# Encoder layer: mLSTM, latent attention, gated merge, feed-forward, gated embedding

A Trainium2 kernel in Tile, and a series of changes to it. Each change is traced through the code, then its result is given.

The kernel runs two groups of 512 tokens with 1024 channels, held as eight 128-partition tiles per group. Most fp32 matmul operands are split into an F32R `hi` and a `lo`, and TensorE adds three products of them in PSUM, while ScalarE, VectorE and GpSimd do the activations, norms and sums. The mLSTM heads, then the attention heads, store their results in DRAM tiles (`hzd`, `ozd`), and the merge projections and the feed-forward layer use `Seven`, which forms a 2 by 2 block product from seven products over operands made by `Ops` or `Loaded`. Every SBUF and PSUM tile comes from a tagged pool with a fixed number of slots, and Tile derives the waits from the accesses. The `dma` helper also keeps its transfers in program order while `queued[0]` is True, which `chain` sets.

## The inputs

The reference program's inputs, by name, type and shape:

~~~text
x_prompt: float32 [1, 512, 1024]
x_sample: float32 [1, 512, 1024]
p_prompt: float32 [1, 1, 512, 256]
p_sample: float32 [1, 1, 512, 256]
g_mix: float32 [1, 1024]
w_in: float32 [1, 1024, 5712]
b_gate: float32 [1, 16]
conv_w: float32 [1, 5, 1024]
g_mhead: float32 [1, 1024]
w_mo: float32 [1, 1024, 1024]
g_q: float32 [1, 256]
w_uq: float32 [1, 256, 1536]
g_kv: float32 [1, 256]
w_ukv: float32 [1, 256, 2048]
w_ao: float32 [1, 1024, 1024]
w_out: float32 [1, 1024, 1024]
g_ffn: float32 [1, 1024]
w_gate: float32 [1, 1024, 2816]
w_up: float32 [1, 1024, 2816]
w_down: float32 [1, 2816, 1024]
w_ple: float32 [1, 256, 1024]
w_ple_gate: float32 [1, 1024, 1024]
g_final: float32 [1024]
~~~

## The kernel

This version passes the check below. Parts that the changes do not touch are left out, as marked.

~~~python
from contextlib import ExitStack
import concourse.bass as bass
import concourse.tile as tile
from concourse import mybir
from concourse._compat import with_exitstack
F32 = mybir.dt.float32
F32R = mybir.dt.float32r
I32 = mybir.dt.int32
AF = mybir.ActivationFunctionType
ALU = mybir.AluOpType
PSUM = bass.MemoryType.PSUM
DRAM = bass.MemoryType.DRAM
P = 128
T = 512
NB = T // P
G = 2
D = 1024
KD = D // P
MH = 4
AH = 8
FF = 2816
NF = FF // P
EPS = 1e-6
NEG = -1.0e30
MAGIC = 0x5F3759DF
FF_PARTS = [8, 8, 6]
COLS = dict(
# ... lines 28 to 30 left out
NCOL = 80
# ... lines 32 to 51 left out
FWD_OFF = [0, 4, 7, 9]
BWD_OFF = [0, 1, 3, 6]
@with_exitstack
def encoder_kernel(ctx: ExitStack, tc: tile.TileContext, a):
# ... lines 56 to 58 left out
        def __init__(self, e):
            self.e = e
# ... lines 61 to 64 left out
            def call(*args, **kw):
                r = f(*args, **kw)
                tc.keep_in_program_order(r)
                return r
            return call
    V, S, E, GP = (Engine(e) for e in (nc.vector, nc.scalar, nc.tensor, nc.gpsimd))
    queued = [False]
    def dma(out, in_):
        r = nc.sync.dma_start(out, in_)
        if queued[0]:
            tc.keep_in_program_order(r)
    cp = ctx.enter_context(tc.tile_pool(name="const", bufs=1))
    sm = ctx.enter_context(tc.tile_pool(name="sm", bufs=1))
    dr = ctx.enter_context(tc.tile_pool(name="dr", bufs=1, space=DRAM))
    ids = [0]
    def nm(s):
        ids[0] += 1
        return f"{s}_{ids[0]}"
    class Slots:
        def __init__(self, name, side=None, **bufs):
            self.ctx = ExitStack()
            self.pool = self.ctx.enter_context(tc.tile_pool(name=name, bufs=1, side=side, reuse_waits="tile"))
            self.bufs = bufs
        def __call__(self, tag, n, dt=F32, shape=(P, T)):
            return self.pool.tile(list(shape), dt, name=nm(n), tag=tag, bufs=self.bufs[tag])
        def close(self):
            self.ctx.close()
    WP = Slots("WP", wst=2, whi=2, wlo=2)
    EV = Slots("EV", ch=2, bk=2)
    class Banks:
        def __init__(self, name, bufs, tags):
            self.ctx = ExitStack()
            self.pool = self.ctx.enter_context(tc.tile_pool(name=name, bufs=1, space=PSUM, reuse_waits="tile"))
            self.bufs = bufs
            self.tags = {n: t for t, ns in tags.items() for n in ns.split()}
        def __call__(self, n):
            t = self.tags[n]
            return self.pool.tile([P, T], F32, name=nm(n), tag=t, bufs=self.bufs[t])
    pb = [None]
    def banks(name, bufs, **tags):
        if pb[0]:
            pb[0].ctx.close()
        pb[0] = Banks(name, bufs, tags) if name else None
    def bank(n="mm"):
        return pb[0](n)
    banks("P1", dict(mm=2, sc=2, tp=2, bc=2), mm="mm", sc="sT nm", tp="ssc tpc vtp ht", bc="bc bd rbc")
    cols = cp.tile([P, NCOL], F32, name="cols")
    dma(cols, a["cols"])
    ident = cp.tile([P, P], F32, name="ident")
    def col(name, i=0):
        o = COLS[name][0] + i
        return cols[:, o : o + 1]
    one = cp.tile([P, 1], F32, name="one")
    GP.memset(one, 1.0)
    onesr = cp.tile([P, P], F32R, name="onesr")
    GP.tensor_copy(out=onesr, in_=one.to_broadcast([P, P]))
    ones = onesr.bitcast(F32)
    rcol = [cp.tile([P, 2 * NB], F32, name=f"rcol{g}") for g in range(G)]
    hg = cp.tile([P, 8], F32, name="hg")
    V.tensor_scalar(out=hg, in0=cols[:, 24:32], scalar1=0.5, scalar2=None, op0=ALU.mult)
    def lo_of(out, src, hi, e=V):
        e.tensor_tensor(out=out, in0=src, in1=hi.bitcast(F32), op=ALU.subtract)
# ... lines 127 to 132 left out
    def weight(src):
        n = src.shape[-1]
        st = WP("wst", "wst", F32, (P, 1024))
        dma(st[:, :n], src)
        hi = WP("whi", "whi", F32R, (P, 1024))
        S.copy(hi[:, :n], st[:, :n])
        lo = WP("wlo", "wlo", F32R, (P, 1024))
        lo_of(lo[:, :n], st[:, :n], hi[:, :n])
        return hi, lo
    last_mm = [None]
    def proj1(w, x, nk=KD, off=0, bn="mm", tok=slice(0, T), mid=None):
        whi, wlo = w
        bk = bank(bn)[:, tok]
        for k in range(nk):
            c = slice(off + k * P, off + (k + 1) * P)
            if mid and k == nk - 3:
                mid()
            hi, lo = (v[:, tok] for v in x[k])
            E.matmul(bk, whi[:, c], hi, start=k == 0, stop=False)
            E.matmul(bk, whi[:, c], lo, start=False, stop=False)
            last_mm[0] = E.matmul(bk, wlo[:, c], hi, start=False, stop=k == nk - 1)
        return bk
    def w8(name):
        return weight(a["w8"][W8[name]])
    def rsqrt(src, n, scale):
        w = 8 if n <= 8 else 32
        def tl(k, dt=F32, bufs=2):
            return sm.tile([P, w], dt, name=nm(k), tag=f"{k}{w}", bufs=1 if w != 8 or k in ("ri", "ru", "rv") else bufs)[:, :n]
# ... lines 161 to 187 left out
    def spread(r, diag, b0=0, nb=NB):
        rh = sm.tile([P, 8], F32R, name=nm("rh"), tag="rh", bufs=2)[:, 0 : 2 * nb]
        V.tensor_copy(out=rh, in_=r)
        rl = sm.tile([P, 8], F32, name=nm("rl"), tag="rl", bufs=2)[:, 0 : 2 * nb]
# ... lines 192 to 211 left out
    def rstd_bank(sqs, n, sl, keep=None, b0=0, nb=NB):
        pc = bank("ssc")
        sumsq(pc, sqs, b0, nb)
        r = rsqrt(pc[:, 0 : 2 * nb], 2 * nb, 1.0 / n)
        if keep is not None:
            V.tensor_copy(out=keep, in_=r)
        return spread(r, lambda: sl("tr", "diag", F32R), b0, nb)
    class SumSq:
        def __init__(self, sl, tag):
            self.sl, self.tag, self.sq = sl, tag, []
        def add(self, src, keep=False, tok=slice(0, T)):
            q = self.sl(self.tag, "sq")
            S.activation(out=q[:, tok], in_=src[:, tok], func=AF.Square)
            if self.sq and not keep:
                V.tensor_tensor(out=self.sq[0][:, tok], in0=self.sq[0][:, tok], in1=q[:, tok], op=ALU.add)
            else:
                self.sq.append(q)
        def rstd_bank(self, n, b0=0, nb=NB):
            return rstd_bank(self.sq, n, self.sl, None, b0, nb)
    def gsplit(src, gcol, sl, tag, n):
        hi = sl(tag, n + "h", F32R)
        S.activation(out=hi, in_=src, func=AF.Copy, scale=gcol)
        lo = sl(tag, n + "l", F32R)
        V.scalar_tensor_tensor(out=lo, in0=src, scalar=gcol, in1=hi.bitcast(F32), op0=ALU.mult, op1=ALU.subtract)
        return hi, lo
    LAT = Slots("LAT", "right", raw=8)
    H = Slots("H", h=32, rs=2)
    MC = Slots("MC", sel=2)
    X0 = Slots("X0", x=16, raw=2, tr=15)
    R = Slots("R", "right", r=12, tr=2)
    h, rs1 = [], []
    xs = [[X0("x", "x") for _ in range(KD)] for _ in range(G)]
    def split_x(g):
        h.append([gsplit(xs[g][k], col("g_mix", k), H, "h", "h") for k in range(KD)])
    def norm_x(g):
        q = xs[g]
        for k in range(KD):
            if k in (2, 5):
                GP.tensor_tensor(out=q[k], in0=q[k], in1=q[k], op=ALU.mult)
            else:
                S.activation(out=q[k], in_=q[k], func=AF.Square)
        for i, j, e in ((2, 5, GP), (0, 1, V), (3, 4, GP), (6, 7, V), (0, 3, V), (2, 6, V), (0, 2, V)):
            e.tensor_tensor(out=q[i], in0=q[i], in1=q[j], op=ALU.add)
        t = H("rs", "rs1")
        S.copy(t, rstd_bank(q[:1], D, X0, rcol[g]))
        rs1.append(t)
    for k in range(KD):
        dma(xs[0][k], a["x0"][k])
        if k == 0:
            wg = w8("gate")
    dma(ident, a["ident"])
    def raw(bk, sl=LAT):
        t = sl("raw", "raw")
        S.copy(t, bk)
        return t
    early = {}
    split_x(0)
    early["gate", 0] = raw(proj1(wg, h[0]), X0)
    wq = w8("cq0")
    for k in range(KD):
        dma(xs[1][k], a["x1"][k])
    early["cq0", 0] = raw(proj1(wq, h[0]))
    split_x(1)
    early["gate", 1] = raw(proj1(wg, h[1]), X0)
    early["cq0", 1] = raw(proj1(wq, h[1]))
    norm_x(0)
    norm_x(1)
    def hproj(w, g, out, bk=None):
        V.tensor_tensor(out=out, in0=rs1[g], in1=proj1(w, h[g]) if bk is None else bk, op=ALU.mult)
        return out
    gsd = [dr.tile([64, T], F32, name=f"gsd{g}") for g in range(G)]
    rid = [dr.tile([16, T], F32, name=f"rid{i}") for i in range(2)]
    lfd = dr.tile([16, T], F32, name="lfd")
    for g in range(G):
        s = EV("ch", "gsb")
        V.tensor_tensor(out=s, in0=early["gate", g], in1=rs1[g], op=ALU.mult)
        S.activation(out=s, in_=s, func=AF.Identity, bias=col("b_gate"))
        for d in range(2):
            for i in range(2):
                lo = 64 + 32 * i + 4 * d
                dma(rid[i][8 * d + 4 * g : 8 * d + 4 * g + 4], s[lo : lo + 4])
        dma(gsd[g], s[0:64])
    for n in ("cq1", "ckv0", "ckv1"):
        w = w8(n)
        for g in range(G):
            early[n, g] = raw(proj1(w, h[g]))
    X0.close()
    nmr = MC.pool.tile([P, T], F32R, name="nmr")
    mcols = [MC.pool.tile([P, 5, NB, 2, 4], F32, name=f"mcols{g}") for g in range(G)]
    identr = MC.pool.tile([P, P], F32R, name="identr")
    V.tensor_copy(out=identr, in_=ident)
    aug = MC.pool.tile([P, 2, NB, 2], F32, name="aug")
    GP.memset(aug, 0.0)
    GP.memset(aug[:, 0, :, 0:1], 1.0)
    esel = MC.pool.tile([P, 64], F32, name="esel")
    dma(esel, a["esel"])
    masks = []
    for d in range(2):
        st = R("tr", "mst")
        dma(st[:, 0:P], a["mask"][d])
        m = MC.pool.tile([P, P], F32R, name=f"mask{d}")
        V.tensor_copy(out=m, in_=st[:, 0:P])
        masks.append(m)
    def row(n):
        return R("r", n)[0:64]
    def dense(n):
        return R.pool.tile([P, 64], F32, name=n)
    lf, u, z, q = dense("lf"), dense("u"), dense("z"), dense("q")
    dma(lf, rid[1].rearrange("r (c t) -> (r c) t", c=8))
    V.scalar_tensor_tensor(out=u, in0=lf, scalar=-1.0, in1=lf, op0=ALU.mult, op1=ALU.min)
    S.activation(out=u, in_=u, func=AF.Exp)
    V.tensor_scalar(out=z, in0=u, scalar1=2.0, scalar2=None, op0=ALU.add)
    V.reciprocal(out=z, in_=z)
# ... lines 325 to 331 left out
    V.scalar_tensor_tensor(out=lf, in0=q, scalar=-2.0, in1=lf, op0=ALU.mult, op1=ALU.add)
    dma(lfd.rearrange("r (c t) -> (r c) t", c=8), lf)
    ri_n = row("rin")
    rf_n = row("rfn")
    for t, r in ((ri_n, rid[0]), (rf_n, lfd)):
        GP.memset(t, 0.0)
        for d in range(2):
            dma(t[32 * d : 32 * d + 8], r[8 * d : 8 * d + 8])
    def flip(dst, src):
        V.tensor_copy(out=dst[0:32], in_=src[0:32])
        V.tensor_copy(out=dst[32:64], in_=src[32:64, ::-1])
    ri = row("ri")
    rf = row("rf")
# ... lines 345 to 351 left out
    A = [row(f"A{d}") for d in range(NB)]
    V.tensor_tensor(out=A[0], in0=ri, in1=b, op=ALU.subtract)
    M = row("M")
    mprev = sm.tile([64, 4], F32, name="mprev")
# ... lines 356 to 396 left out
    hzd = [[dr.tile([P, T], F32, name=f"hzd{g}_{c}") for c in range(8)] for g in range(G)]
    mst = [None] * MH
    def mlstm_proj(hd):
# ... lines 400 to 419 left out
        for g in range(G):
# ... lines 421 to 434 left out
            for i in range(NB):
                src = bks[i // 2][:, 256 * (i % 2) : 256 * (i % 2) + 256]
                hi_, lo_ = (v2[n][:, i, 0:256] for n in range(2))
                sc = rcol[g][:, 2 * i : 2 * i + 1]
                S.activation(out=hi_, in_=src, func=AF.Copy, scale=sc)
                V.scalar_tensor_tensor(
                    out=lo_, in0=src, scalar=sc, in1=hi_.bitcast(F32), op0=ALU.mult, op1=ALU.subtract
# ... lines 442 to 444 left out
        for g in range(G):
            (qh, ql), (kh, kl) = qk[g]
            st = []
            for j in range(NB):
                c = slice(j * P, (j + 1) * P)
                bk = bank("sT")
                E.matmul(bk, kh[:, c], qh, start=True, stop=False)
                E.matmul(bk, kh[:, c], ql, start=False, stop=False)
                E.matmul(bk, kl[:, c], qh, start=False, stop=True)
                s = M1("S", "st")
                S.activation(out=s, in_=bk, func=AF.Copy, scale=0.25 * P**-0.5)
                st.append(s)
            sts.append(st)
        to = [[None] * 2 for _ in range(G)]
        for c in range(2):
            w = w8(f"o{2 * hd + c}")
            for g in range(G):
                to[g][c] = hproj(w, g, M1("to", "to"))
                S.activation(out=to[g][c], in_=to[g][c], func=AF.Tanh, scale=0.5)
                hc = hg[:, 2 * hd + c : 2 * hd + c + 1]
                S.activation(out=to[g][c], in_=to[g][c], func=AF.Identity, scale=hc, bias=hc)
        mst[hd] = (sts, va, to)
    def mlstm_chain(hd, g):
        sts, va, to = mst[hd]
        st = sts[g]
        hm = M2("hm", "hm", F32, (P, NB, 256))
        ssq = sm.tile([P, NB], F32, name=nm("ssm"), tag="ssm", bufs=2)
        dn = sm.tile([P, 2 * NB], F32, name=nm("dn"), tag="dn", bufs=2)
        rc = sm.tile([P, 2 * NB], F32, name=nm("rc"), tag="rc", bufs=2)
        for d in range(2):
            sel = MC("sel", "sel", F32R, (P, P))
            rw = 32 * d + 4 * g + hd
            GP.tensor_copy(out=sel, in_=esel[:, rw : rw + 1].to_broadcast([P, P]))
            b0 = bank("bc")
            E.matmul(b0, sel, nmr, start=True, stop=True)
            b1 = bank("bd")
            E.matmul(b1, sel, nmr, start=True, stop=False)
            E.matmul(
                b1.rearrange("p (a b) -> p a b", a=NB), identr, masks[d][:, None, :].to_broadcast([P, NB, P]),
                start=False, stop=True,
            )
            w = M2("w", "w", F32, (P, 10 * P))
# ... lines 487 to 489 left out
            for j in range(NB):
                blocks = range(j, NB) if d == 0 else range(0, j + 1)
                for n, i in enumerate(blocks):
                    src = b1 if i == j else b0
                    S.activation(
                        out=w[:, (offs[j] + n) * P : (offs[j] + n + 1) * P],
                        in_=src[:, i * P : (i + 1) * P],
                        func=AF.Exp,
                        bias=mcols[g][:, abs(i - j), j, d, hd : hd + 1],
                    )
                lo_i, hi_i = blocks[0], blocks[-1] + 1
# ... lines 501 to 504 left out
            for i in range(NB):
# ... lines 506 to 516 left out
                e = NB * d + i
                S.activation(out=dn[:, e : e + 1], in_=bk[:, 256:257], func=AF.Abs)
                V.tensor_scalar(
                    out=dn[:, e : e + 1], in0=dn[:, e : e + 1], scalar1=mcols[g][:, 4, i, d, hd : hd + 1],
# ... lines 521 to 523 left out
                if d == 0:
                    S.activation(out=hm[:, i, :], in_=bk[:, 0:256], func=AF.Copy, scale=rc[:, e : e + 1])
                else:
                    V.scalar_tensor_tensor(
                        out=hm[:, i, :], in0=bk[:, 0:256], scalar=rc[:, e : e + 1], in1=hm[:, i, :],
                        op0=ALU.mult, op1=ALU.add,
                    )
                    S.activation(out=bk[:, 0:256], in_=hm[:, i, :], func=AF.Square, accum_out=ssq[:, i : i + 1])
        rs = rsqrt(ssq, NB, 1.0 / 256)
        for i in range(NB):
            V.tensor_scalar(out=hm[:, i, :], in0=hm[:, i, :], scalar1=rs[:, i : i + 1], scalar2=None, op0=ALU.mult)
        for c in range(2):
            tp = bank("ht")
            for i in range(NB):
                E.transpose(tp[:, i * P : (i + 1) * P], hm[:, i, c * P : (c + 1) * P], ident)
            zt = EV("ch", "hz")
            V.tensor_tensor(out=zt, in0=to[g][c], in1=tp, op=ALU.mult)
            dma(hzd[g][2 * hd + c], zt)
    def lat_norms():
        pairs = [(n, gn, g) for n, gn in (("ckv", "g_kv"), ("cq", "g_q")) for g in range(G)]
        pc = bank("ssc")
        for j, (n, gn, g) in enumerate(pairs):
            sq = [M1("tr", "sq") for _ in range(2)]
            for i in range(2):
                S.activation(out=sq[i], in_=early[f"{n}{i}", g], func=AF.Square)
            GP.tensor_tensor(out=sq[0], in0=sq[0], in1=sq[1], op=ALU.add)
            sumsq(pc[:, 8 * j : 8 * j + 8], sq[:1])
        ro = sm.tile([P, 32], F32, name="ro")
        for j, (n, gn, g) in enumerate(pairs):
            c = slice(8 * j, 8 * j + 8)
            V.tensor_tensor(out=ro[:, c], in0=pc[:, c], in1=rcol[g], op=ALU.mult)
            V.tensor_tensor(out=ro[:, c], in0=ro[:, c], in1=rcol[g], op=ALU.mult)
        r = rsqrt(ro, 32, 1.0 / 256)
        for j, (n, gn, g) in enumerate(pairs):
            c = slice(8 * j, 8 * j + 8)
            V.tensor_tensor(out=r[:, c], in0=r[:, c], in1=rcol[g], op=ALU.mult)
            bc = spread(r[:, c], lambda: M1("tr", "diag", F32R))
            for i in range(2):
                t = early[f"{n}{i}", g]
                V.scalar_tensor_tensor(out=t, in0=t, scalar=col(gn, i), in1=bc, op0=ALU.mult, op1=ALU.mult)
# ... lines 564 to 569 left out
        if hd < MH - 1:
            mlstm_proj(hd + 1)
    tmd = [[dr.tile([P, T], F32, name=f"tmd{g}_{c}") for c in range(KD)] for g in range(G)]
    tad = [[dr.tile([P, T], F32, name=f"tad{g}_{c}") for c in range(KD)] for g in range(G)]
    def merge_gate(name, dst, c):
        w = w8(f"{name}{c}")
        for g in range(G):
            t = hproj(w, g, EV("bk", "tg"))
            S.activation(out=t, in_=t, func=AF.Tanh, scale=0.5)
            dma(dst[g][c], t)
    bulk = [(n, d, c) for c in range(KD) for n, d in (("gm", tmd), ("ga", tad))]
    for _ in range(BULK[0]):
        merge_gate(*bulk.pop(0))
    M2.close()
    M1.close()
    MC.close()
    banks("P2", dict(mm=2, pj=1, sc=2, tp=2, av=1), mm="mm", pj="pj", sc="sc", tp="pt", av="av")
    Q = Slots("Q", tr=3, qkv=12, qst=4, p=3, ph=1, pl=1)
    QL = Slots("QL", lat=16)
# ... lines 589 to 592 left out
    WX = Slots("WX", "right", wst=2, s3=2, wp=1)
    vd = [[dr.tile([NB, P, T], F32, name=f"vd{g}{i}") for i in range(2)] for g in range(G)]
    for half in range(2):
        whi, wlo = weight(a["wv"][half])
        for g in range(G):
            for i in range(NB):
                bk = bank()
                for k in range(2):
                    n = slice(T * k, T * k + T)
                    hi, lo = (x[:, i * P : (i + 1) * P] for x in lat["ckv"][g][k])
                    E.matmul(bk, hi, whi[:, n], start=k == 0, stop=False)
                    E.matmul(bk, lo, whi[:, n], start=False, stop=False)
                    E.matmul(bk, hi, wlo[:, n], start=False, stop=k == 1)
                t = EV(("ch", "bk")[i % 2], "av")
                S.copy(t, bk)
                dma(vd[g][half][i], t)
    ozd = [[dr.tile([P, T], F32, name=f"ozd{g}_{c}") for c in range(AH)] for g in range(G)]
    cos = Q.pool.tile([P, T], F32, name="cos")
    dma(cos, a["cos"])
    sin = Q.pool.tile([P, T], F32, name="sin")
    dma(sin, a["sin"])
    def rope(src, nblk):
        n = 32 * nblk
        r = Q("tr", "rp")
        V.tensor_tensor(out=r[0:n], in0=src[0:n], in1=cos[0:n], op=ALU.mult)
        s = Q("tr", "rs")
        for i in range(nblk):
            o = i ^ 1
            V.tensor_tensor(
                out=s[32 * o : 32 * o + 32], in0=src[32 * i : 32 * i + 32], in1=sin[32 * i : 32 * i + 32], op=ALU.mult
            )
        V.tensor_tensor(out=r[0:n], in0=r[0:n], in1=s[0:n], op=ALU.add)
        return r
    kst = []
    for g in range(G):
        gs = Q("tr", "gs")
        dma(gs[0:64], gsd[g])
        r = rope(gs, 2)
        kh = Q.pool.tile([P, T], F32R, name=f"kh{g}")
        kl = Q.pool.tile([P, T], F32R, name=f"kl{g}")
# ... lines 633 to 636 left out
        kst.append((kh, kl))
    scale = (128 + 64) ** -0.5
    qst = [[None] * 2 for _ in range(G)]
    def attn_proj(hd, g, wa):
        if hd % 2 == 0:
            r = rope(proj1(wa, lat["cq"][g], 2, 0, "pj"), 4)
            st0 = Q("qst", "qs0", F32R)
            st1 = Q("qst", "qs1", F32R)
            S.copy(st0[0:64], r[0:64])
            S.copy(st1[64:128], r[64:128])
            V.tensor_tensor(out=st0[64:128], in0=r[0:64], in1=st0[0:64].bitcast(F32), op=ALU.subtract)
            V.tensor_tensor(out=st1[0:64], in0=r[64:128], in1=st1[64:128].bitcast(F32), op=ALU.subtract)
            qst[g] = [st0, st1]
        qn = split(proj1(wa, lat["cq"][g], 2, 256, "pj"), Q, "qkv", "qn")
        kn = split(proj1(wa, lat["ckv"][g], 2, 512, "pj"), Q, "qkv", "kn")
        vt = Q("tr", "avt")
        c = hd % 4 * P
        dma(vt.rearrange("p (a b) -> p a b", a=NB), vd[g][hd // 4].rearrange("a p c -> p a c")[:, :, c : c + P])
        vn = split(vt, Q, "qkv", "vn", GP)
        return qn, kn, vn, qst[g][hd % 2]
    def attn(hd, g, ops):
        (qh, ql), (nh, nl), (vh, vl), q2 = ops
        kh, kl = kst[g]
        ph = Q("ph", "aph", F32R, (P, NB, T))
        pl = Q("pl", "apl", F32R, (P, NB, T))
        for i in range(NB):
            c = slice(i * P, (i + 1) * P)
            bk = bank("sc")
            E.matmul(bk, qh[:, c], nh, start=True, stop=False)
            E.matmul(bk, qh[:, c], nl, start=False, stop=False)
            E.matmul(bk, ql[:, c], nh, start=False, stop=False)
            E.matmul(bk, q2[:, c], kh, start=False, stop=False)
            E.matmul(bk, q2[:, c], kl, start=False, stop=True)
            mx = sm.tile([P, 4], F32, name=nm("mx"), tag="mx", bufs=4)
            V.tensor_reduce(out=mx[:, 0:1], in_=bk, axis=mybir.AxisListType.X, op=ALU.max)
            V.tensor_scalar(out=mx[:, 1:2], in0=mx[:, 0:1], scalar1=-scale, scalar2=None, op0=ALU.mult)
            p = Q("p", "p")
            S.activation(out=p, in_=bk, func=AF.Exp, bias=mx[:, 1:2], scale=scale, accum_out=mx[:, 2:3])
            V.reciprocal(out=mx[:, 3:4], in_=mx[:, 2:3])
            if i != 1:
                S.activation(out=p, in_=p, func=AF.Copy, scale=mx[:, 3:4])
            else:
                V.tensor_scalar(out=p, in0=p, scalar1=mx[:, 3:4], scalar2=None, op0=ALU.mult)
            tp = bank("pt")
            for j in range(NB):
                E.transpose(tp[:, j * P : (j + 1) * P], p[:, j * P : (j + 1) * P], ident)
            tp3 = tp.rearrange("p (a b) -> p a b", a=NB)
            S.copy(ph[:, :, c], tp3)
            lo_of(pl[:, :, c], tp3, ph[:, :, c])
        ob = bank("av")
        for j in range(NB):
            c = slice(j * P, (j + 1) * P)
            E.matmul(ob, vh[:, c], ph[:, j], start=j == 0, stop=False)
            E.matmul(ob, vl[:, c], ph[:, j], start=False, stop=False)
            E.matmul(ob, vh[:, c], pl[:, j], start=False, stop=j == NB - 1)
        o = EV("ch", "oz")
        S.copy(o, ob)
        dma(ozd[g][hd], o)
    def load(src, sl=EV, tag="bk", n="ld"):
        t = sl(tag, n)
        dma(t, src)
        return t
    late = {}
    NAMES = ("P1", "P2", "P7", "P6", "P5", "Q4", "P3")
    def op(name, n, dt):
        return (H if name in ("P1", "P2", "P7", "P6") else late["OP"])("h", n, dt)
    class Ops:
        def __init__(self, raw, tmp, sums):
            self.raw, self.tmp, self.sums = raw, tmp, sums
            self.r, self.t, self.x = {}, {}, {}
        def get(self, n, k):
            if (n, k) not in self.r:
                self.r[n, k] = self.raw({"a": 0, "b": 1, "c": 0, "d": 1}[n], k + 4 * (n in "cd"))
            return self.r[n, k]
        def part(self, name, k):
            if name in ("P1", "P2", "P3"):
                return self.get({"P1": "a", "P2": "c", "P3": "d"}[name], k)
            add = self.sums(name).tensor_tensor
            if name == "P7":
                t = self.t[k] = self.tmp() or self.get("b", k)
                add(out=t, in0=self.get("b", k), in1=self.get("d", k), op=ALU.subtract)
            elif name == "P6":
                t = self.t[k]
                add(out=t, in0=t, in1=self.get("a", k), op=ALU.subtract)
            elif name == "P5":
                t = self.get("a", k)
                add(out=t, in0=t, in1=self.get("b", k), op=ALU.subtract)
            elif k in self.t:
                t = self.t[k]
                add(out=t, in0=t, in1=self.get("c", k), op=ALU.add)
            else:
                t = self.get("c", k)
                add(out=t, in0=t, in1=self.get("a", k), op=ALU.subtract)
                add(out=t, in0=t, in1=self.get("d", k), op=ALU.subtract)
            return t
        def need(self, name, ks=range(4)):
            x = self.x.setdefault(name, [])
            for k in ks:
                if len(x) == k:
                    src = self.part(name, k)
                    hi = op(name, "xh", F32R)
                    S.copy(hi, src)
                    lo = op(name, "xl", F32R)
                    lo_of(lo, src, hi)
                    x.append((hi, lo))
    wpn = [0]
    def wpair():
        sl, tag = ((WP, "whi"), (WP, "wlo"), (WX, "wp"), (WP, "whi"), (WP, "wlo"))[wpn[0] % 5]
        wpn[0] += 1
        return sl(tag, "wp", F32R, (P, 1024))
# ... lines 747 to 752 left out
    class Seven:
        def __init__(self, srcs, kh, ops, out):
            n = kh * P
            st = []
            for sl, src in zip((WP, WX), srcs):
                t = sl("wst", "wst", F32, (P, 1024))
                dma(t[:, : 2 * n], src)
                st += [t[:, 0:n], t[:, n : 2 * n]]
            self.st, self.n, self.kh, self.ops, self.out = st, n, kh, ops, out
            self.bk, self.hook = {}, None
        def weights(self, name):
            n, (a11, a12, a21, a22) = self.n, self.st
            if name == "P1":
                src = a11
            elif name == "P2":
                src = a12
            elif name == "P7":
                src = WX("s3", "s3")[:, :n]
                GP.tensor_tensor(out=src, in0=a11, in1=a21, op=ALU.add)
                GP.tensor_tensor(out=a21, in0=a21, in1=a22, op=ALU.add)
            elif name == "P6":
                GP.tensor_tensor(out=a11, in0=a11, in1=a21, op=ALU.add)
                src = a11
            elif name == "P5":
                src = a21
            elif name == "Q4":
                src = a22
            else:
                GP.tensor_tensor(out=a12, in0=a12, in1=a11, op=ALU.add)
                src = a12
            return wsplit(src)
        def product(self, name):
            whi, wlo = self.weights(name)
            b, first = {"P1": ("b1", 1), "P6": ("b1", 0), "P5": ("b1", 0), "P3": ("b1", 0), "P2": ("b0", 1),
                        "P7": ("b2", 1), "Q4": ("b2", 0)}[name]
            if first:
                self.bk[b] = bank(b)
            bk = self.bk[b]
            sk = dict(skip_group_check=True)
            for k in range(self.kh):
                c = slice(k * P, (k + 1) * P)
                hi, lo = self.ops.x[name][k]
                E.matmul(bk, whi[:, c], hi, start=bool(first) and k == 0, stop=False, **sk)
                E.matmul(bk, whi[:, c], lo, start=False, stop=False, **sk)
                E.matmul(bk, wlo[:, c], hi, start=False, stop=k == self.kh - 1, **sk)
            if name == "P3" and self.hook:
                self.hook()
            self.out(name, self.bk)
    def chain(quads, head=False, look=4):
        order = [(0, n) for n in ("P1", "P2", "P7")]
        if head:
            order = [(0, "P1"), (0, "P2"), (1, "P1"), (1, "P2"), (0, "P7"), (0, "P6"), (0, "P5"), (0, "Q4"), (1, "P7"), (0, "P3")]
        for i in range(1 if head else 0, len(quads)):
            for n in ("P6", "+P1", "P5", "+P2", "Q4", "+P7", "P3"):
                if n[0] != "+":
                    order.append((i, n))
                elif i + 1 < len(quads):
                    order.append((i + 1, n[1:]))
        made = {}
        queued[0] = True
        def make(i):
            if i < len(quads) and i not in made:
                made[i] = quads[i][1]()
        for at, (q, n) in enumerate(order):
            for i, m in order[at : at + look + 1]:
                quads[i][0].need(m)
            make(q)
            if n == "P3":
                made[q].hook = lambda q=q: make(q + 2)
            made[q].product(n)
        queued[0] = False
    def outputs(put):
        keep = {}
        def out(name, bk):
            if name in ("P1", "P6", "P5"):
                t = late["OP"]("ev", "u")
                S.copy(t, bk["b1"])
                keep[name] = t
            if name in ("P2", "P5", "Q4"):
                t = keep[{"P2": "P1", "P5": "P5", "Q4": "P6"}[name]]
                b = bk["b0" if name == "P2" else "b2"]
                V.tensor_tensor(out=t, in0=b, in1=t, op=ALU.add if name == "P2" else ALU.subtract)
                put({"P2": (0, 0), "P5": (1, 1), "Q4": (1, 0)}[name], t)
            if name == "P3":
                put((0, 1), bk["b1"])
        return out
    evn = [0]
    def ev4(n):
        evn[0] += 1
        return EV(("ch", "bk")[evn[0] % 2], n)
    def load4(src):
        t = ev4("ld")
        dma(t, src)
        return t
    stage = [(H, "rs"), (H, "rs"), (EV, "bk"), (EV, "bk")]
    raws = [0]
    def hraw(g, k):
        raws[0] += 1
        return load(hzd[g][k], *stage[raws[0] % 4])
    hops = Ops(hraw, None, lambda n: V if n == "P7" else GP)
    hops.tmp = lambda: None
    wa = weight(a["wa"][0])
    ops = [attn_proj(0, g, wa) for g in range(G)]
    for _ in range(BULK[1]):
        merge_gate(*bulk.pop(0))
    for hd in range(AH):
        if hd < AH - 1:
            wa = weight(a["wa"][hd + 1])
        else:
            QL.close()
            X2 = Slots("X2", "right", x=16)
            hops.r, hops.t = {}, {}
            hops.raw = lambda g, k: load(hzd[g][k], X2, "x")
        for g in range(G):
            attn(hd, g, ops[g])
            if hd < AH - 1:
                ops[g] = attn_proj(hd + 1, g, wa)
            if hd in HOPS:
                for n in ("P1", "P2", "P7", "P6"):
                    hops.need(n, [2 * HOPS.index(hd) + g])
        for _ in range(BULK[2 + hd]):
            merge_gate(*bulk.pop(0))
    assert not bulk
    Q.close()
    late["OP"] = Slots("OP", h=24, sg=4, ev=8)
    z1d = [[dr.tile([P, T], F32, name=f"z1d{g}_{c}") for c in range(KD)] for g in range(G)]
    yr = [[None] * KD for _ in range(G)]
    banks("PF", dict(b0=2, b1=3, b2=2, sp=1), b0="b0", b1="b1", b2="b2", sp="sp")
    def put_z(c):
        def put(at, t):
            cc, g = c + 4 * at[0], at[1]
            m = load4(tmd[g][cc])
            V.scalar_tensor_tensor(out=m, in0=m, scalar=1.0, in1=t, op0=ALU.add, op1=ALU.mult)
            dma(z1d[g][cc], m)
        return put
    def put_y(c):
        def put(at, t):
            cc, g = c + 4 * at[0], at[1]
            z = load4(z1d[g][cc])
            y = load(tad[g][cc], late["OP"] if c == 0 else X2, "sg" if c == 0 else "x")
            V.scalar_tensor_tensor(out=y, in0=y, scalar=1.0, in1=t, op0=ALU.add, op1=ALU.mult)
            V.tensor_tensor(out=y, in0=y, in1=z, op=ALU.add)
            yr[g][cc] = y
        return put
    oops = Ops(lambda g, k: load(ozd[g][k], X2, "x"), lambda: late["OP"]("ev", "t"), lambda n: V if n == "P7" else GP)
    def pair(kind, c, ops, put):
        return ops, lambda: Seven([a["w8"][W8[f"{kind}{i}"]] for i in (c, c + 4)], 4, ops, outputs(put))
    chain([pair("mo", c, hops, put_z(c)) for c in range(4)] + [pair("ao", c, oops, put_y(c)) for c in range(4)])
    y = [[None] * KD for _ in range(G)]
    for g in range(G):
        for k in (0, 4, 1, 5, 2, 6, 3, 7):
            t = yr[g][k]
            hi = H("h", "yh", F32R)
            S.activation(out=hi, in_=t, func=AF.Copy, scale=0.5)
            lo = H("h", "yl", F32R)
            V.scalar_tensor_tensor(out=lo, in0=t, scalar=0.5, in1=hi.bitcast(F32), op0=ALU.mult, op1=ALU.subtract)
            y[g][k] = (hi, lo)
    OP = late["OP"]
    banks("P3", dict(mm=5, tp=1, bc=2), mm="mm", tp="ssc", bc="rbc")
    class Sl:
        def __call__(self, tag, n, dt=F32, shape=(P, T)):
            return OP("ev" if tag in ("ch", "tr") else "h", n, dt, shape)
# ... lines 915 to 918 left out
    def sums(g, b0=0, nb=NB):
        pc[g] = bank("ssc")
        sumsq(pc[g], ss[g].sq, b0, nb)
    def inv(g, nb=NB):
        r2[g] = rsqrt(pc[g][:, 0 : 2 * nb], 2 * nb, 1.0 / D)
    def hn(g, k):
        t = OP("h", "hn")
        V.scalar_tensor_tensor(out=t, in0=x2[g][k], scalar=col("g_ffn", k), in1=rs2[g], op0=ALU.mult, op1=ALU.mult)
        return t
    h2 = Ops(hn, lambda: OP("ev", "t"), lambda n: GP if n == "Q4" else V)
    def spread2(g):
        rs2[g] = spread_f32(r2[g])
# ... lines 931 to 955 left out
    emd = [[dr.tile([P, T], F32, name=f"emd{g}_{c}") for c in range(KD)] for g in range(G)]
# ... lines 957 to 986 left out
    def sg_tile():
        sl_, tag = ((H, "rs"), (OP, "sg"), (EV, "ch"), (OP, "sg"), (EV, "bk"))[sgn[0] % 5]
        sgn[0] += 1
        return sl_(tag, "sg")
    def gate_up(f1, f2):
        sg, ac = {}, {}
        def gate(at, t):
            sg[at] = sg_tile()
            S.activation(out=sg[at], in_=t, func=AF.Silu)
        def up(at, t):
# ... lines 997 to 999 left out
            if len(ac) == 4:
# ... lines 1001 to 1006 left out
                for n, t_ in zip(NAMES, (a_, c_, t3, t2, t1, t4, d_)):
                    actd[f1, n] = dr.tile([P, T], F32, name=nm("actd"))
                    dma(actd[f1, n], t_)
        def make(kind, put):
            return h2, lambda: Seven([a["w8"][W8[f"{kind}{f}"]] for f in (f1, f2)], 4, h2, outputs(put))
        return [make("fg", gate), make("fu", up)]
    class Loaded:
        def __init__(self, f0, nk):
            self.f0, self.nk, self.x = f0, nk, {}
        def need(self, name):
            if name not in self.x:
                self.x[name] = []
                for j in range(self.nk):
                    src = load(actd[self.f0 + j, name], OP, "ev")
                    hi = op(name, "xh", F32R)
                    S.copy(hi, src)
                    lo = op(name, "xl", F32R)
                    lo_of(lo, src, hi)
                    self.x[name].append((hi, lo))
    def add_to(c1, c2):
        def put(to, b, op=ALU.add):
            V.tensor_tensor(out=to, in0=to, in1=b, op=op)
        def out(name, bk):
            if name == "P1":
                put(x2[0][c1], bk["b1"])
            elif name == "P2":
                put(x2[0][c1], bk["b0"])
            elif name == "P6":
                put(x2[0][c2], bk["b1"], ALU.subtract)
            elif name == "P5":
                put(x2[1][c2], bk["b1"], ALU.subtract)
                put(x2[1][c2], bk["b2"])
            elif name == "Q4":
                put(x2[0][c2], bk["b2"])
            elif name == "P3":
                put(x2[1][c1], bk["b1"])
# ... lines 1043 to 1065 left out
    def halves(c):
        st = (WP, WX)[c % 2]("wst", "wst", F32, (P, 1024))
        dma(st, a["w8"][W8[f"pg{c}"]])
        return [wsplit(st[:, j * T : (j + 1) * T]) for j in range(2)]
    def proj2(ws, x, tok=slice(0, T), mid=None):
        bk = bank()[:, tok]
        for k in range(KD):
            if mid and k == 4:
                mid()
            whi, wlo = ws[k // 4]
            c = slice(k % 4 * P, k % 4 * P + P)
            hi, lo = (v[:, tok] for v in x[k])
            E.matmul(bk, whi[:, c], hi, start=k == 0, stop=False)
            E.matmul(bk, whi[:, c], lo, start=False, stop=False)
            E.matmul(bk, wlo[:, c], hi, start=False, stop=k == KD - 1)
        return bk
    def embed(c, g, bk, tok=slice(0, T), bp=None, keep=False):
        bp = load(emd[g][c], OP, "ev") if bp is None else bp
        t, x = sl("h", "pt")[:, tok], x2[g][c][:, tok]
        S.activation(out=t, in_=bk, func=AF.Tanh, scale=0.5)
        V.scalar_tensor_tensor(out=t, in0=t, scalar=1.0, in1=bp[:, tok], op0=ALU.add, op1=ALU.mult)
        V.scalar_tensor_tensor(out=x, in0=t, scalar=0.5, in1=x, op0=ALU.mult, op1=ALU.add)
        ss[g].add(x2[g][c], keep, tok)
    def finish(g, cs, b0=0, nb=NB):
        tok, n = slice(b0 * P, (b0 + nb) * P), nb * P
        per = T // n
        for c0 in range(cs[0], cs[-1] + 1, per):
            ob = sl("h", "o")
            for i in range(per):
                c = c0 + i
                V.scalar_tensor_tensor(
                    out=ob[:, i * n : (i + 1) * n], in0=x2[g][c][:, tok], scalar=col("g_final", c), in1=rs2[g],
                    op0=ALU.mult, op1=ALU.mult,
                )
            dma(
                a[f"out{g}"][c0 : c0 + per][:, :, tok].rearrange("c p t -> p c t"),
                ob.rearrange("p (c t) -> p c t", c=per),
            )
    def spread3(g, b0=0, nb=NB):
        rs2[g] = spread_f32(r2[g], b0, nb)
    for c in range(LEAD):
        w = halves(c)
        for g in range(G):
            embed(c, g, proj2(w, x3[g]))
    for c in range(LEAD, KD):
        embed(c, 0, proj2(halves(c), x3[0]))
    w = halves(LEAD)
    pinned[0] = True
    last, cs = None, list(range(LEAD, KD - 2))
    for s, c in enumerate(cs):
        nxt = halves(c + 1)
        bk = proj2(w, x3[1], mid=(lambda: sums(0)) if s == 0 else (lambda: spread3(0)) if s == 1 else None)
        if s == 0:
            inv(0)
        if last:
            embed(*last)
        if s >= 2:
            finish(0, [2 * s - 4, 2 * s - 3])
        last = (c, 1, bk)
        w = nxt
    ws = [w, halves(KD - 1)]
    bps = [load(emd[1][c], OP, "ev") for c in range(KD - 2, KD)]
    toks = [slice(0, T // 2), slice(T // 2, T)]
    H0 = NB // 2
    bk = [proj2(ws[0], x3[1], toks[0])]
    embed(*last)
    finish(0, [4, 5])
    bk.append(proj2(ws[1], x3[1], toks[0]))
    embed(KD - 2, 1, bk[0], toks[0], bps[0])
    finish(0, [6])
    bk.append(proj2(ws[0], x3[1], toks[1]))
    embed(KD - 1, 1, bk[1], toks[0], bps[1])
    finish(0, [7])
    sums(1, 0, H0)
    inv(1, H0)
    bk.append(proj2(ws[1], x3[1], toks[1]))
    embed(KD - 2, 1, bk[2], toks[1], bps[0])
    spread3(1, 0, H0)
    first = rs2[1]
    finish(1, [0, 1], 0, H0)
    embed(KD - 1, 1, bk[3], toks[1], bps[1], True)
    finish(1, [2, 3], 0, H0)
    sums(1, H0, H0)
    inv(1, H0)
    finish(1, [4, 5], 0, H0)
    spread3(1, H0, H0)
    rs2[1], second = first, rs2[1]
    finish(1, [6, 7], 0, H0)
    rs2[1] = second
    finish(1, list(range(KD)), H0, H0)
    pinned[0] = False
    OP.close()
    H.close()
    EV.close()
    WP.close()
    X2.close()
    WX.close()
    banks(None, None)
LEAD = 2
HOPS = (4, 5)
LATN = (3, 0)
BULK = [10, 2, 1, 1, 0, 2, 0, 0, 0, 0]
# ... lines 1168 to 1171 left out
    def chunked(w):
        k, n = w.shape
        return np.ascontiguousarray(w.reshape(k // P, P, n // P, P).transpose(2, 1, 0, 3)).reshape(n // P, P, k)
    def tr(x):
        return np.ascontiguousarray(x.T).reshape(-1, P, T)
# ... lines 1177 to 1210 left out
    def put(name, v):
        o, n = COLS[name]
        cols[:, o : o + n] = v
# ... lines 1214 to 1233 left out
def kernel(**inputs):
# ... lines 1235 to 1239 left out
    a = {k: nc.dram_tensor(k, v.shape, F32, kind="ExternalInput").ap() for k, v in arrays.items()}
    for g in range(G):
        a[f"out{g}"] = nc.dram_tensor(f"out{g}", (KD, P, T), F32, kind="ExternalOutput").ap()
# ... lines 1243 to 1247 left out
~~~

## The check

Each version is built for the chip and then run in the instruction-level simulator with its race detector on. The run must end, and the outputs must be finite and agree with the reference within bounds. A version can fail by a data race (a PSUM bank conflict among them), a semaphore race, a deadlock, NaN or inf, wrong values, a read of memory that it has not written, or a refusal by the build. The simulator fills memory that was never written with NaN and refuses most reads of bytes that still belong to an earlier tile. Tile gives a tile its slot at its first write; tiles of one tag take their slots in the order in which the code first writes them, while other ready work may be reordered; a deadlock over slots is found when the kernel is built.

## Change 1, to the kernel above

~~~diff
--- before.py
+++ after.py
@@ -1141,17 +1141,15 @@
     bk.append(proj2(ws[1], x3[1], toks[1]))
     embed(KD - 2, 1, bk[2], toks[1], bps[0])
     spread3(1, 0, H0)
-    first = rs2[1]
-    finish(1, [0, 1], 0, H0)
-    embed(KD - 1, 1, bk[3], toks[1], bps[1], True)
-    finish(1, [2, 3], 0, H0)
+    finish(1, [0, 1, 2, 3], 0, H0)
+    embed(KD - 1, 1, bk[3], toks[1], bps[1])
     sums(1, H0, H0)
     inv(1, H0)
-    finish(1, [4, 5], 0, H0)
+    rs_ = rs2[1]
     spread3(1, H0, H0)
-    rs2[1], second = first, rs2[1]
-    finish(1, [6, 7], 0, H0)
-    rs2[1] = second
+    rs2[1], rs_ = rs_, rs2[1]
+    finish(1, [4, 5, 6, 7], 0, H0)
+    rs2[1] = rs_
     finish(1, list(range(KD)), H0, H0)
     pinned[0] = False
     OP.close()
~~~

The change regroups group 1's last output writes around its second-half normalisation, swaps rs2[1] through rs_, and drops the keep argument from the final embed. Two things are to be checked: whether the first-half scale that rs_ names stays intact until finish(1, [4, 5, 6, 7], 0, H0) has read it, and whether ss[1].sq holds every channel's squares for the second-half tokens when sums(1, H0, H0) reads it.

`spread3` rebinds `rs2[1]`. Here `rs_ = rs2[1]` saves the first-half scale, `spread3(1, H0, H0)` puts the second-half scale in `rs2[1]`, and `rs2[1], rs_ = rs_, rs2[1]` exchanges them. `finish(1, [4, 5, 6, 7], 0, H0)` thus reads the first, and after `rs2[1] = rs_` the last `finish` reads the second. Tile keeps a slot until its tile's readers are done. Two group 1 scales are alive together, the number the kernel above holds when `finish(1, [6, 7], 0, H0)` reads `first`; group 0's scale has its last reader in `finish(0, [7])`. The saved scale stays intact.

Without `keep`, `SumSq.add` adds `q[:, tok]` into `self.sq[0][:, tok]` instead of appending `q`. `embed(KD - 1, 1, bk[3], toks[1], bps[1])` so puts channel 7's squares for tokens 256 to 511 into `sq[0]`, which already holds the other channels' squares. `sums(1, H0, H0)` follows in the code and reads that tile, so Tile makes it wait. A one-entry list is valid: `norm_x` passes `q[:1]`. The moved first-half `finish` calls read columns 0 to 255 of `x2[1]`, which this `embed` leaves alone.

Verdict: it passes the check.

Result: the version passed the check.

## Change 2, on top of change 1

~~~diff
--- before.py
+++ after.py
@@ -861,7 +861,7 @@
         else:
             QL.close()
             X2 = Slots("X2", "right", x=16)
-            hops.r, hops.t = {}, {}
+            hops.r = {}
             hops.raw = lambda g, k: load(hzd[g][k], X2, "x")
         for g in range(G):
             attn(hd, g, ops[g])
~~~

The change clears only hops.r, and no longer hops.t, when hops switches its loads to X2 before the last attention head. Two things are to be checked: whether the tiles that hops.t names still own their bk slots when part forms Q4, and whether hops.t[k] plus c equals the Q4 operand that the else branch forms from c, a and d.

For each `k`, `hraw` cycles `stage`: `a` and `d` go to `rs`, `c` and `b` to `bk`, with two slots per tag. `hops.tmp` returns `None`, so `hops.t[k]` is the `b` tile itself. The entries now stay, so Q4 reads `t[0]` and `t[1]` in `chain`, and these two keep both `bk` slots. At head 5, `c` for `k = 2` needs a `bk` slot, with its `b` behind it. P7 and P6 need that `b`, so `a` and `d` for 2 keep both `rs` slots and `a` for 3 waits.

`t[0]` and `t[1]` are freed only after Q4 adds `c`, which `hops.r = {}` makes a new load, issued by `need` at `at = 3`. With `queued[0]` True, DMAs keep code order, and `dma(z1d[g][cc], m)` stands earlier, at `at = 1`. That store needs the whole P2 product, whose operand for `k = 2` is split from the waiting `c`. The circle is closed.

The values would agree: `t` plus `c` is b - d - a + c, and the else branch gives c - (a - b) - d.

Verdict: it deadlocks.

Result: the version deadlocked.

~~~text
DeadlockException: Deadlock detected!
Tile ld_1334_7809 (needed by I-7810, InstDMACopy from kernel.py::73) is waiting for a slot of tag 'bk' of pool 'EV' (bufs=2); all of that tag's slots are held by ld_1247_7484, ld_1288_7636.
Tile ld_1377_7976 (needed by I-7977, InstDMACopy from kernel.py::73) is waiting for a slot of tag 'rs' of pool 'H' (bufs=2); all of that tag's slots are held by ld_1331_7803, ld_1338_7817.
Tile wp_1554_8717 (needed by I-8718, InstTensorCopy from kernel.py::750) is waiting for a slot of tag 'wp' of pool 'WX' (bufs=1); all of that tag's slots are held by wp_1515_8566.
Tile wp_1548_8674 (needed by I-8675, InstTensorCopy from kernel.py::750) is waiting for a slot of tag 'whi' of pool 'WP' (bufs=2); all of that tag's slots are held by wp_1492_8488, wp_1529_8611.
[cut]
~~~

## Change 3, on top of change 1

~~~diff
--- before.py
+++ after.py
@@ -721,9 +721,6 @@
             elif name == "P5":
                 t = self.get("a", k)
                 add(out=t, in0=t, in1=self.get("b", k), op=ALU.subtract)
-            elif k in self.t:
-                t = self.t[k]
-                add(out=t, in0=t, in1=self.get("c", k), op=ALU.add)
             else:
                 t = self.get("c", k)
                 add(out=t, in0=t, in1=self.get("a", k), op=ALU.subtract)
@@ -809,7 +806,7 @@
                 elif i + 1 < len(quads):
                     order.append((i + 1, n[1:]))
         made = {}
-        queued[0] = True
+        queued[0] = False
         def make(i):
             if i < len(quads) and i not in made:
                 made[i] = quads[i][1]()
~~~

The change makes every Ops object form Q4 from c, a and d, and sets queued[0] to False during chain. Two things are to be checked: whether a already holds a minus b, and a, c and d can keep their slots without a cycle, when Q4 is formed, and whether chain's loads and stores obtain slots and correct data without being kept in program order.

In `chain`'s order P5 precedes Q4, so `a` holds a - b and Q4 becomes c - a + b - d, equal to the removed sum. For `h2`, however, `hn` puts `a`, `b`, `c` and `d` in tag `h` of OP, where `op` also puts the P5, Q4 and P3 operands: 3 names, 4 values of `k`, hi and lo, or 24 tiles for `h=24`. `need` forms each once for all the quads: 22 blocks, two blocks and two quads per `gate_up`. While one operand is missing, the few `b1` and `b2` banks and the eight `ev` slots stop the quads after a few, so the other 23 stay held.

The last of the 24 is a `lo`, written by `lo_of(lo, src, hi)`. Its `src` is `a` for P5, `d` for P3 and now `c` for Q4, each an `hn` tile in `h`; the removed branch used `t[k]`, in `ev`. So 23 operands and `src` fill 24 slots. The `lo` waits for a slot, and `src` is released only after the `lo` is written.

Unpinned DMAs still get Tile's waits for their data; this circle contains no DMA.

Verdict: it deadlocks.

Result: the version deadlocked.

~~~text
DeadlockException: Deadlock detected!
Tile xl_2055_11008 (needed by I-11009, InstTensorTensor from kernel.py::126) is waiting for a slot of tag 'h' of pool 'OP' (bufs=24); all of that tag's slots are held by hn_1941_10590, xh_2032_10950, xh_2034_10954, xh_2036_10958, xh_2038_10962, xh_2040_10967, xh_2042_10972, xh_2044_10977, xh_2046_10982, xh_2048_10988, xh_2050_10994, xh_2052_11000, xh_2054_11006, xl_2033_10952, xl_2035_10956, xl_2037_10960, xl_2039_10964, xl_2041_10969, xl_2043_10974, xl_2045_10979, xl_2047_10984, xl_2049_10990, xl_2051_10996, xl_2053_11002.
Tile wst_2132_11491 (needed by I-11492, InstDMACopy from kernel.py::73) is waiting for a slot of tag 'wst' of pool 'WP' (bufs=2); all of that tag's slots are held by wst_2085_11205, wst_2103_11337.
[cut]
~~~

## Change 4, on top of change 1

~~~diff
--- before.py
+++ after.py
@@ -816,11 +816,10 @@
         for at, (q, n) in enumerate(order):
             for i, m in order[at : at + look + 1]:
                 quads[i][0].need(m)
-            make(q)
-            if n == "P3":
-                made[q].hook = lambda q=q: make(q + 2)
+            for i, m in order[at : at + 2]:
+                if i not in made:
+                    made[i] = quads[i][1]()
             made[q].product(n)
-        queued[0] = False
     def outputs(put):
         keep = {}
         def out(name, bk):
@@ -842,15 +841,14 @@
         return EV(("ch", "bk")[evn[0] % 2], n)
     def load4(src):
         t = ev4("ld")
-        dma(t, src)
+        nc.sync.dma_start(t, src)
         return t
-    stage = [(H, "rs"), (H, "rs"), (EV, "bk"), (EV, "bk")]
-    raws = [0]
     def hraw(g, k):
-        raws[0] += 1
-        return load(hzd[g][k], *stage[raws[0] % 4])
-    hops = Ops(hraw, None, lambda n: V if n == "P7" else GP)
-    hops.tmp = lambda: None
+        t = load(hzd[g][k], X2, "x")
+        S.activation(out=t, in_=t, func=AF.Copy, scale=hg[:, k : k + 1])
+        return t
+    tmps = [(H, "rs"), (H, "rs"), (EV, "bk"), (EV, "bk")]
+    hops = Ops(hraw, lambda: (lambda s: s[0](s[1], "t"))(tmps.pop(0)), lambda n: V if n == "P7" else GP)
     wa = weight(a["wa"][0])
     ops = [attn_proj(0, g, wa) for g in range(G)]
     for _ in range(BULK[1]):
@@ -861,15 +859,12 @@
         else:
             QL.close()
             X2 = Slots("X2", "right", x=16)
-            hops.r, hops.t = {}, {}
-            hops.raw = lambda g, k: load(hzd[g][k], X2, "x")
+            for n in ("P1", "P2", "P7"):
+                hops.need(n)
         for g in range(G):
             attn(hd, g, ops[g])
             if hd < AH - 1:
                 ops[g] = attn_proj(hd + 1, g, wa)
-            if hd in HOPS:
-                for n in ("P1", "P2", "P7", "P6"):
-                    hops.need(n, [2 * HOPS.index(hd) + g])
         for _ in range(BULK[2 + hd]):
             merge_gate(*bulk.pop(0))
     assert not bulk
~~~

The change loads the hops operands into X2 before the last head, scales them by hg in hraw, alters when Seven objects are made, and changes which DMAs are pinned. Two things are to be checked: whether each hops operand carries the hg factor exactly once, counting mlstm_proj, and whether wst, ch, bk and x slots can be freed in the resulting order with queued[0] left True.

`hg` is 0.5 times `cols[:, 24:32]`. `mlstm_proj` still applies `scale=hc, bias=hc`, which turns the tanh into hg(tanh + 1), and `mlstm_chain` stores that times `tp` in `hzd[g][2 * hd + c]`. Each tile of `hzd` thus already carries the factor. The new `hraw` loads `hzd[g][k]` and runs `S.activation(out=t, in_=t, func=AF.Copy, scale=hg[:, k : k + 1])`, where `k` is the same 2 * hd + c. `get` keeps the tile, so this happens once per operand, and every `a`, `b`, `c` and `d` carries hg squared.

The sums in `part` and the seven products are linear, so `put_z` receives the projection of hg²·x in place of hg·x. The extra factor sits inside the contraction, and `put_y` adds the attention branch to `z` before any later norm, so no later norm divides it out.

The slots hold. The three `need` calls load 16 tiles into the 16 `x` slots, so Q4 finds `c` in `self.r` and frees the `rs` and `bk` tiles without a pinned DMA. Quad q + 2 is made after quad q's P3, so two `wst` slots per pool suffice. Leaving `queued[0]` True changes only DMA order. Both outputs are wrong.

Verdict: it gives wrong values.

Result: the version gave wrong values.

~~~text
output 0 (1, 512, 1024): relative error 9.924e-01 (under 2e-2 is asked for); farthest at (0, 90, 174): -3.569962739944458 for 1.5790902376174927
output 1 (1, 512, 1024): relative error 9.903e-01 (under 2e-2 is asked for); farthest at (0, 5, 955): -2.466428756713867 for 2.206744432449341
~~~

## Change 5, on top of change 1

~~~diff
--- before.py
+++ after.py
@@ -461,8 +461,6 @@
             for g in range(G):
                 to[g][c] = hproj(w, g, M1("to", "to"))
                 S.activation(out=to[g][c], in_=to[g][c], func=AF.Tanh, scale=0.5)
-                hc = hg[:, 2 * hd + c : 2 * hd + c + 1]
-                S.activation(out=to[g][c], in_=to[g][c], func=AF.Identity, scale=hc, bias=hc)
         mst[hd] = (sts, va, to)
     def mlstm_chain(hd, g):
         sts, va, to = mst[hd]
@@ -537,8 +535,8 @@
             for i in range(NB):
                 E.transpose(tp[:, i * P : (i + 1) * P], hm[:, i, c * P : (c + 1) * P], ident)
             zt = EV("ch", "hz")
-            V.tensor_tensor(out=zt, in0=to[g][c], in1=tp, op=ALU.mult)
-            dma(hzd[g][2 * hd + c], zt)
+            V.scalar_tensor_tensor(out=zt, in0=to[g][c], scalar=1.0, in1=tp, op0=ALU.add, op1=ALU.mult)
+            nc.sync.dma_start(hzd[g][2 * hd + c], zt)
     def lat_norms():
         pairs = [(n, gn, g) for n, gn in (("ckv", "g_kv"), ("cq", "g_q")) for g in range(G)]
         pc = bank("ssc")
@@ -576,7 +574,7 @@
         for g in range(G):
             t = hproj(w, g, EV("bk", "tg"))
             S.activation(out=t, in_=t, func=AF.Tanh, scale=0.5)
-            dma(dst[g][c], t)
+            nc.sync.dma_start(dst[g][c], t)
     bulk = [(n, d, c) for c in range(KD) for n, d in (("gm", tmd), ("ga", tad))]
     for _ in range(BULK[0]):
         merge_gate(*bulk.pop(0))
@@ -605,12 +603,12 @@
                     E.matmul(bk, hi, wlo[:, n], start=False, stop=k == 1)
                 t = EV(("ch", "bk")[i % 2], "av")
                 S.copy(t, bk)
-                dma(vd[g][half][i], t)
+                nc.sync.dma_start(vd[g][half][i], t)
     ozd = [[dr.tile([P, T], F32, name=f"ozd{g}_{c}") for c in range(AH)] for g in range(G)]
     cos = Q.pool.tile([P, T], F32, name="cos")
-    dma(cos, a["cos"])
+    nc.sync.dma_start(cos, a["cos"])
     sin = Q.pool.tile([P, T], F32, name="sin")
-    dma(sin, a["sin"])
+    nc.sync.dma_start(sin, a["sin"])
     def rope(src, nblk):
         n = 32 * nblk
         r = Q("tr", "rp")
~~~

The change removes the hg affine step from mlstm_proj, adds one to the tanh while forming zt, and issues several transfers directly through nc.sync.dma_start. Two things are to be checked: whether the product stored in hzd, or a later step that reads it, still carries the factor held in hg, and whether the direct transfers keep the ordering that dma gave them under queued[0].

`to[g][c]` is tanh of half the gate after `S.activation(out=to[g][c], in_=to[g][c], func=AF.Tanh, scale=0.5)`. In the version it starts from, the next step made it hg·tanh + hg, which is hg(tanh + 1), and `zt` was that times `tp`. Now `zt` is (tanh + 1)·`tp`. The constant one is restored by `scalar=1.0` with `op0=ALU.add`, but the multiplication by `hg`, which holds 0.5 times the eight columns `cols[:, 24:32]`, is gone.

The readers of `hzd` are untouched by the diff: `hraw` loads the tile, `part` adds and subtracts, `need` splits, and `Seven` multiplies by the same `mo` weights. They gave the right result on operands that held hg, so they now project x in place of hg·x. The missing factor is one value per partition and tile, inside the contraction, and no later norm can supply it. `z1d`, and through `put_y` both groups' outputs, take wrong values.

The direct transfers lose nothing. `queued[0]` starts False and only `chain` sets it, after all of these calls, so `dma` pinned none of them; Tile still tracks their accesses.

Verdict: it gives wrong values.

Result: the version gave wrong values.

~~~text
output 0 (1, 512, 1024): relative error 9.116e-01 (under 2e-2 is asked for); farthest at (0, 234, 344): -2.3602211475372314 for 2.1008942127227783
output 1 (1, 512, 1024): relative error 9.143e-01 (under 2e-2 is asked for); farthest at (0, 395, 91): 3.706345319747925 for -1.1746547222137451
~~~
